# A change to a kernel

A Trainium2 kernel in raw Bass. Each change is traced through the code before it is run; then its result is given, and at the end why.

## The inputs

From the reference program:

~~~python
D_MODEL = 1024
BATCH = 1
SEQ = 1024
DEPTH = 1
DEC_BATCH = 8
DEC_SEQ = 4
PAST_LEN = 2048
PAGE_SIZE = 128
NORM_EPS = 1e-6
SSD_D_INNER = D_MODEL
SSD_HEAD_DIM = 64
SSD_N_HEADS = SSD_D_INNER // SSD_HEAD_DIM
SSD_N_GROUPS = 4
SSD_D_STATE = 128
SSD_CONV = 4
SSD_CHUNK = 128
SSD_CONV_DIM = SSD_D_INNER + 2 * SSD_N_GROUPS * SSD_D_STATE
ATT_WINDOWS = (128, 512, 2048)
ATT_DILATIONS = (1, 4, 16)
ATT_N_GROUPS = 3
ATT_HEADS = 8
ATT_HEAD_DIM = 64
ATT_WIDTH = ATT_HEADS * ATT_HEAD_DIM
ROPE_DIM = ATT_HEAD_DIM // 4
ROPE_THETA = 500000.0
MEM_LEN = 256
MEM_HEADS = 4
MEM_HEAD_DIM = 128
MEM_WIDTH = MEM_HEADS * MEM_HEAD_DIM
N_BRANCHES = 3
IN_SIZES = (SSD_D_INNER, SSD_CONV_DIM, SSD_N_HEADS, ATT_N_GROUPS * 3 * ATT_WIDTH, ATT_WIDTH, MEM_WIDTH, MEM_WIDTH, N_BRANCHES * D_MODEL)
D_IN_PROJ = sum(IN_SIZES)
NEG_INF = -1e30
kernel_name = 'hybrid_ssd_dilated_attn_decoder_step'
~~~

The reference program's inputs, by name, type and shape:

~~~text
x_prompt: float32 [1, 1024, 1024]
x_sample: float32 [8, 4, 1024]
mem_prompt: float32 [1, 256, 1024]
cache_win128_kv: float32 [8, 128, 2, 8, 64]
cache_win512_kv: float32 [8, 512, 2, 8, 64]
cache_win2048_kv: float32 [8, 2048, 2, 8, 64]
cache_mem_kv: float32 [8, 256, 2, 4, 128]
state_conv: float32 [8, 3, 2048]
state_ssm: float32 [8, 16, 64, 128]
norm_in_w: float32 [1024]
w_in: float32 [1024, 12304]
conv_w: float32 [4, 2048]
conv_b: float32 [2048]
dt_bias: float32 [16]
a_log: float32 [16]
d_skip: float32 [16]
ssd_norm_w: float32 [1024]
mem_norm_w: float32 [1024]
w_mem_kv: float32 [1024, 1024]
w_br_ssd: float32 [1024, 1024]
w_br_att: float32 [512, 1024]
w_br_mem: float32 [512, 1024]
w_out: float32 [1024, 1024]
norm_f_w: float32 [1024]
~~~

## The kernel

This version passes the check below. Parts that the changes do not touch are left out, as marked.

~~~python
from contextlib import ExitStack
import numpy as np
import concourse.bass as bass
from concourse import mybir
F32 = mybir.dt.float32
F32R = mybir.dt.float32r
ALU = mybir.AluOpType
ACT = mybir.ActivationFunctionType
AX = mybir.AxisListType.X
P = 128
D = 1024
KT8 = D // P
SEQ = 1024
NB = SEQ // P
BS, TS = 8, 4
NS = BS * TS
TOK = SEQ + NS
MEM = 256
HEADS, HD = 8, 64
AW = HEADS * HD
MH, MD = 4, 128
GROUPS = ((128, 1), (512, 4), (2048, 16))
NG = len(GROUPS)
SH, SP, SG, SN = 16, 64, 4, 128
# ... lines 25 to 33 left out
CW = 256
THIRD = TOK // 3
OROW = AW + 2 * HEADS
HROW = OROW // 2
HH = HEADS // 2
NFT = 48
FT_XBC, FT_GATE, FT_QMEM, FT_ZMEM = 0, 16, 40, 44
def constants():
    i = np.arange(P)
    ident = (i[:, None] == i[None, :]).astype(np.float32)
# ... lines 44 to 67 left out
    for half in range(2):
# ... lines 69 to 71 left out
        new.append(np.where(mine & (kt[None, :] <= t_of[:, None]), np.float32(0), neg))
        new.append(np.where(mine & (kt[None, :] == t_of[:, None]), np.float32(0), neg))
# ... lines 74 to 82 stand in the diff
        offset += a.shape[1]
    return np.ascontiguousarray(np.concatenate(list(parts.values()), 1), dtype=np.float32), at
# ... lines 85 to 89 left out
N_MEM_FILL, N_TAIL_FILL, N_SAMPLE_FILL = 8, 2, 9
# ... lines 91 to 94 left out
def plan():
    chunks, sched = [], []
# ... lines 97 to 107 left out
    def project(n):
        kind = chunks[n][0]
# ... lines 110 to 116 stand in the diff
                steps = steps[:4] + [("silu", n, 0)] + steps[4:] + [("silu", n, 1)]
        else:
            steps = [("tok", n, t) for t in range(NB + 1)]
        return steps
# ... lines 121 to 124 left out
    def beside(todo, fillers):
        steps = []
# ... lines 127 to 129 left out
    def heads_steps(qkv):
        steps, waiting = [], []
        for n in qkv:
            kind = chunks[n][0]
            for t in range(NB + 1):
                now = [waiting.pop(0)] if len(waiting) >= 3 or (kind == "v" and waiting) else []
                steps.append(now + [("tok", n, t)])
                if kind != "v" and t < NB:
                    waiting.append(("turn", n, t))
# ... lines 139 to 148 left out
    def spread(groups, steps):
        out, done = [], 0
        for i, g in enumerate(groups):
            out += g
            upto = len(steps) * (i + 1) // len(groups)
            for step in steps[done:upto]:
# ... lines 155 to 166 stand in the diff
            sched.insert(len(sched) - 4, ("dt_rows",))
    fillers = []
    def take(k):
        got = []
        for _ in range(k):
# ... lines 172 to 190 left out
    values = []
# ... lines 192 to 195 left out
    def gate_steps(k):
        steps = []
# ... lines 198 to 200 left out
    steps = gate_steps(N_SAMPLE_FILL)
# ... lines 202 to 222 left out
    steps = gate_steps(1)
    for i, x in enumerate([[("sod", 15)], [("soT", 5)], [("sout", 2)], [], [("ssd_setup",)], [("tail",)], [("ssd_dA",)]]):
        sched += x + steps[i]
    core = []
# ... lines 227 to 244 left out
    steps = []
# ... lines 246 to 256 left out
    for i in range(4):
        n = chunk("p2", 2 * i, "w_br_ssd", CW * i)
        sched += [("p2", n, f, j) for f in range(2) for j in range(3)] + [("split", n)]
    for i in range(4):
        n = chunk("out", i, "w_out", CW * i)
        sched += [("out", n, t) for t in range(NB + 1)] + [("split", n)]
# ... lines 263 to 272 stand in the diff
    n_chunks = len(chunks)
# ... lines 274 to 278 left out
    proj = {}
# ... lines 280 to 283 left out
    slot_of, slot_stores, turned = {}, [], {}
    for s in sched:
        if s[0] != "tok":
            continue
        _, n, t = s
        kind, detail = chunks[n][0], chunks[n][1]
        if kind == "mv" or (kind == "v" and t < NB):
            continue
        slot_of[s] = len(slot_of)
# ... lines 293 to 296 left out
        else:
            g = detail[0]
            stores = ((t == NB - 1), (t % 2), 1)[g]
        slot_stores.append(int(stores))
    for s in sched:
        if s[0] == "turn":
# ... lines 303 to 308 stand in the diff
            roped[s] = len(roped)
    stored_before = [[0] * 4]
    for c, k in enumerate(slot_stores):
# ... lines 312 to 332 left out
    proj_before, stored_feats, perm_at, np_ = {}, {}, {}, 0
    for s in sched:
        proj_before[s] = np_
        stored_feats[s] = len({x[1:3] for x in proj if x[0] == "feat" and proj[x] < np_})
        np_ += s in proj
        if s[0] == "perm":
# ... lines 339 to 346 stand in the diff
        def sb(stack, name, shape, dt=F32):
            return stack.enter_context(nc.sbuf_tensor(name, shape, dt))
        def dram(name, shape):
            return nc.dram_tensor(name, shape, F32, kind="Internal").ap()
        featT = dram("feat_T", [NFT, P, TOK])
        zrow = dram("z_rows", [TOK, D])
# ... lines 353 to 358 left out
        bank = [ctx.enter_context(nc.psum_tensor(f"bank{i}", [P, 512], F32)) for i in range(8)]
        con = sb(ctx, "con", [P, NCONST])
        def table(name):
            a, b = CONST_AT[name]
            return con[:, a:b]
        w_raw = sb(ctx, "w_raw", [P, KT8, CW])
        w_hi = sb(ctx, "w_hi", [P, 2, KT8, CW], F32R)
        w_lo = sb(ctx, "w_lo", [P, 2, KT8, CW], F32R)
        small = sb(ctx, "small", [P, 64])
        dtv = sb(ctx, "dtv", [P, 9 * SH])
        hrow = sb(ctx, "hrow", [P, 3, SH])
        stage = ExitStack()
        rows = sb(stage, "rows", [P, 4, CW])
        fraw_a = sb(stage, "fraw_a", [P, 3 + SEQ + BS * (TS + 3)])
        soft = sb(stage, "soft", [P, 2, 4, CW])
        softT = sb(stage, "softT", [P, 2, 4, 2, P])
        obuf = sb(stage, "obuf", [P, 2, OROW])
# ... lines 376 to 383 stand in the diff
        stage = ExitStack()
        rows_r = sb(stage, "rows_r", [P, 4 * CW], F32R)
        sb(stage, "below_soft_r", [P, 3 + SEQ + BS * (TS + 3)])
# ... lines 387 to 390 left out
        stage = ExitStack()
# ... lines 392 to 399 left out
        stage = ExitStack()
        yBh = sb(stage, "y_s_hi", [P, KT8, TOK], F32R)
        stage.close()
        stage = ExitStack()
        orows = sb(stage, "orows", [P, NB + 1, D])
        stage.close()
        stage = ExitStack()
        sb(stage, "front", [P, KT8 * TOK])
        fwide = sb(stage, "fstage", [P, 2, TOK + NS])
        fstage = fwide[:, :, 0:TOK]
        hTw = sb(stage, "hT_hi", [P, KT8, TOK + NS], F32R)
        hTh = hTw[:, :, 0:TOK]
        hTl = sb(stage, "hT_lo", [P, KT8, TOK], F32R)
# ... lines 413 to 418 left out
        KmT = sb(area, "KmT", [P, MH, MEM])
# ... lines 420 to 428 left out
        QT = sb(area, "QT", [P, 4, SEQ])
        KTt = sb(area, "KT", [P, 4, SEQ])
        V = sb(area, "V", [P, NB, AW])
# ... lines 432 to 509 left out
        s_const = sem("s_const")
# ... lines 511 to 521 left out
        s_pj = sem("s_pj")
        s_pjev = sem("s_pjev")
# ... lines 524 to 526 left out
        s_turned = sem("s_turned")
# ... lines 528 to 546 left out
        s_dte = sem("s_dte")
# ... lines 548 to 550 left out
        def wsrc(n):
            _, _, src, col = chunks[n]
# ... lines 553 to 557 left out
        def token_cols(buf, k, g, b):
            if g == 2 and PASSES[PASS_AT.get(2, 0)][1] == 4:
                lo = 2 * P * (b % 4) + b // 4
                return buf[:, k, lo:lo + 2 * P - 1:2]
            return buf[:, k, P * b:P * b + P]
        def kv_rows(g, b, kv, c0, n):
            out = outs[2 + g].rearrange("a t s h d -> (a t) s (h d)")[:, kv, c0:c0 + n]
            if g == 0:
                return [(0, P, out)] if b == NB - 1 else []
# ... lines 567 to 578 stand in the diff
                return dst[:, 0:SEQ].rearrange("p (e r n) -> p r e n", e=2, r=4)
            return dst[:, 0:SEQ].rearrange("p (r n) -> p r n", r=new if old == 1 else SEQ // old)
        def perm_in(i, src):
            old, new = PASSES[i]
            if old == 4 and new == 8:
                return src[:, 0:SEQ].rearrange("p (r n e) -> p r e n", e=2, r=4)
            return src[:, 0:SEQ].rearrange("p (n r) -> p r n", r=new if old == 1 else SEQ // old)
        def third_parts(u, j):
            lo, hi = THIRD * j, THIRD * j + THIRD
# ... lines 588 to 612 left out
        def norm_dst(i, hi, q):
            ks = slice(4 * q, 4 * q + 4)
# ... lines 615 to 618 left out
        def keys(a):
# ... lines 620 to 622 left out
            _, g, b, _ = u
# ... lines 624 to 629 left out
        for s in sched:
            if s in proj:
                last_of_chunk[s[1]] = s
        chunk_end = {n: proj[s] + 1 for n, s in last_of_chunk.items()}
        n_norm = 11
# ... lines 635 to 641 stand in the diff
        for s in sched:
            if s[0] != "tok":
                continue
            kind, detail = chunks[s[1]][0], chunks[s[1]][1]
            if kind == "mv":
# ... lines 647 to 697 left out
        s_par = sem("s_par")
# ... lines 699 to 743 left out
        s_prmh = sem("s_prmh")
        s_prml = sem("s_prml")
# ... lines 746 to 761 left out
        for n, (kind, b, g, t) in enumerate(sets):
# ... lines 763 to 769 left out
        def keys_evicted(eng, v):
            if on_act[v]:
# ... lines 772 to 778 stand in the diff
            return 16 * len(range(i, 2 * len(sets), NRING))
# ... lines 780 to 851 left out
        def _(sp):
# ... lines 853 to 857 left out
            for s in sched:
                if s[0] == "norm_a":
# ... lines 860 to 864 left out
                    if i == 0:
                        sp.dma_start(normw[:, 0, :], io["mem_norm_w"].partition_broadcast(P)).then_inc(s_const, 16)
                        sp.dma_start(con[:, 0:P], io["const"][:, 0:P]).then_inc(s_const, 16)
                    if i == 2:
                        sp.dma_start(normw[:, 1, :], io["norm_in_w"].partition_broadcast(P)).then_inc(s_x[2], 16)
# ... lines 870 to 877 stand in the diff
                        sp.wait_ge(s_wlo, n)
                    for i, src in enumerate(wsrc(n)):
# ... lines 880 to 890 left out
                elif s[0] == "sprep":
# ... lines 892 to 907 left out
                    if g == 0:
                        qz_stored(sp)
                        for h in range(MH):
                            sp.dma_start(mq[:, h, :], featT[FT_QMEM + h, :, SEQ:]).then_inc(s_spz, 16)
                            sp.dma_start(mzs[:, h, :], featT[FT_ZMEM + h, :, SEQ:]).then_inc(s_spz, 16)
                        sp.dma_start(zas[0:NS, :], zarow[SEQ:]).then_inc(s_spz, 16)
# ... lines 914 to 947 left out
                elif s[0] == "p1g":
                    _, ft, br = s
# ... lines 950 to 1014 left out
        def _(pool):
# ... lines 1016 to 1023 left out
            for s in sched:
# ... lines 1025 to 1141 left out
                elif s[0] == "ssd" and s[2] == 6:
                    c = s[1]
                    pool.wait_ge(s_dys, c + 1)
                    cols = slice(P * c, P * c + P) if c < NB else slice(SEQ, TOK)
# ... lines 1146 to 1176 left out
        def _(act):
            nchain = [0]
            def link(ins):
                nchain[0] += 1
                ins.then_inc(s_act, 1)
                act.wait_ge(s_act, nchain[0])
            def split_hi(n):
                act.wait_ge(s_w, 32 * (n + 1))
                if n >= 2:
                    act.wait_ge(s_pj, chunk_end[n - 2])
                act.activation(w_hi[:, n % 2, :, :], w_raw[:, :, :], ACT.Copy).then_inc(s_whi, 1)
            def value_hi(n):
# ... lines 1189 to 1192 left out
                act.activation(v_hi(n), kvring[:, q % NRING, :], ACT.Copy).then_inc(s_vh, 1)
            for s in sched:
                if s[0] == "norm_a":
                    i = s[1]
                    m = P if i < 10 else NS
                    act.wait_ge(s_x[i % 3], 16 * (i // 3 + 1) + 16 * (i % 3 == 2))
# ... lines 1199 to 1207 stand in the diff
                    for q in range(2):
                        src = bank[3 + 2 * (i % 2) + q][:, :].rearrange("p (k n) -> p k n", k=4)[:, :, 0:m]
                        act.activation(norm_dst(i, True, q), src, ACT.Copy).then_inc(s_hhi, 1)
                elif s[0] in ("split0", "split"):
                    n = s[1] if s[0] == "split0" else s[1] + 2
                    if n < n_chunks:
# ... lines 1214 to 1232 stand in the diff
                    psum = bank[u % 3][0:m, 0:CW]
                    func = ACT.Silu if kind in ("z", "za") else ACT.Copy
                    if kind == "mv":
                        dst = Vm[:, t, CW * detail:CW * detail + CW]
                    elif kind == "v" and t < NB:
                        g, half = detail
                        dst = V[:, t, CW * half:CW * half + CW]
# ... lines 1240 to 1245 left out
                    else:
                        c = slot_of[s]
                        dst = rows[0:m, c % 4, :]
                        if c >= 4:
                            if c - 4 in turn_of_slot:
                                act.wait_ge(s_turn, turn_of_slot[c - 4] + 1)
                            if stored_before[c][c % 4]:
                                act.wait_ge(s_row[c % 4], 16 * stored_before[c][c % 4])
                    act.wait_ge(s_pj, u + 1)
                    act.activation(dst, psum, func).then_inc(s_pjev, 1)
                elif s[0] == "feat":
                    _, n, f, j = s
# ... lines 1258 to 1274 left out
                    act.wait_ge(s_pj, u + 1)
                    if conv:
                        fraw = fraw_of(conv_no[(n, f)])
                        if j < 2:
                            act.activation(fraw[:, 3 + THIRD * j:3 + THIRD * j + THIRD], psum, ACT.Copy).then_inc(s_pjev, 1)
                        else:
                            k0 = SEQ - 2 * THIRD
                            act.activation(fraw[:, 3 + 2 * THIRD:3 + SEQ], psum[:, 0:k0], ACT.Copy)
                            act.activation(fraw[:, 3 + SEQ:].rearrange("p (b t) -> p b t", t=TS + 3)[:, :, 3:],
                                           psum[:, k0:].rearrange("p (b t) -> p b t", t=TS), ACT.Copy).then_inc(s_pjev, 1)
                    else:
                        func = ACT.Copy if ft in raw_gates or FT_QMEM <= ft < FT_ZMEM else (ACT.Sigmoid if ft < FT_QMEM else ACT.Silu)
                        for c0, c1, to in third_parts(u, j):
                            dst = kept(ft) if ft >= FT_QMEM else fstage[:, k % 2, :]
                            ins = act.activation(dst[:, to], psum[:, c0:c1], func)
                        ins.then_inc(s_pjev, 1)
                elif s[0] == "perm":
                    act.wait_ge(s_pj, proj_before[s])
                    for j in range(2):
# ... lines 1294 to 1303 stand in the diff
                    k = feat_no[(s[1], s[2])]
                    act.wait_ge(s_conv, conv_no[(s[1], s[2])] + 1)
                    act.activation(fstage[:, k % 2, :], fstage[:, k % 2, :], ACT.Silu).then_inc(s_silu, 1)
# ... lines 1307 to 1321 left out
                elif s[0] == "ptrans":
# ... lines 1323 to 1327 left out
                    act.activation(softT[:, a % 2, 0:2, 0:kb, :],
                                   bank[5][:, 0:2 * kb * P].rearrange("p (h k n) -> p h k n", h=2, k=kb), ACT.Copy).then_inc(s_ptA, 1)
# ... lines 1330 to 1333 left out
                elif s[0] == "mturn":
# ... lines 1335 to 1338 left out
                    act.activation(mst[:, b % 2, :], bank[3 + b % 2][:, :], ACT.Copy).then_inc(s_mge, 1)
                elif s[0] == "sprep":
# ... lines 1341 to 1346 left out
                    else:
                        act.activation(qS[0:NS, g - 1, :], qkS[:, 0, :], ACT.Copy).then_inc(s_qsh, 1)
                    act.wait_ge(s_snp, g + 1)
                    act.activation(sTn[:, g, :], bank[7][0:NS, 0:256], ACT.Copy).then_inc(s_snc, 1)
# ... lines 1351 to 1470 left out
                elif s[0] == "ssd_st":
                    act.wait_ge(s_eo, BS)
                    act.activation(yoT[:, :, :], bank[7][:, 0:KT8 * NS].rearrange("p (i n) -> p i n", i=KT8), ACT.Copy).then_inc(s_ec, 1)
# ... lines 1474 to 1478 left out
                elif s[0] == "tail":
                    late_free(act)
                    act.wait_ge(s_szt, 2)
                    for i in range(4):
                        act.activation(Lflat[0:35, 512 * i:512 * i + 512], bank[3 + i][0:35, :], ACT.Copy).then_inc(s_tle, 1)
                elif s[0] == "p2":
                    _, n, f, j = s
# ... lines 1486 to 1491 left out
                    act.activation(mTh[:, ft, THIRD * j:THIRD * j + THIRD], yraw2[:, THIRD * j:THIRD * j + THIRD], ACT.Copy).then_inc(s_mh, 1)
                elif s[0] == "out" and chunks[s[1]][1] == 3:
# ... lines 1494 to 1498 left out
                    act.activation(osq[0:m, :], orows[0:m, t, :], ACT.Square, accum_out=small[0:m, 44 + t:45 + t]).then_inc(s_sq, 1)
                    act.wait_ge(s_var, n_norm + NB + 1 + t + 1)
                    act.activation(small[0:m, 44 + t:45 + t], small[0:m, 44 + t:45 + t], ACT.Sqrt).then_inc(s_rstd, 1)
        @block.vector
        def _(dve):
            nchain = [0]
            def link(ins):
                nchain[0] += 1
                ins.then_inc(s_dve, 1)
                dve.wait_ge(s_dve, nchain[0])
            def split_lo(n):
                dve.wait_ge(s_whi, n + 1)
                dve.tensor_tensor(w_lo[:, n % 2, :, :], w_raw[:, :, :], w_hi[:, n % 2, :, :].bitcast(F32),
                                  ALU.subtract).then_inc(s_wlo, 1)
            def value_lo(n):
                q = len(sets) + n
                dve.wait_ge(s_vh, n + 2)
                dve.tensor_tensor(v_lo(n), kvring[:, q % NRING, :], v_hi(n).bitcast(F32), ALU.subtract).then_inc(s_vl, 1)
            zero_col = table("diag")[:, 0:1]
            where = [(g, tok) for _, g, tok in key_prod.values()]
            def sum_heads(x):
                g, tok = where[x]
                dve.wait_ge(s_km, x + 1)
                dve.tensor_reduce(sT[:, g, 8 * tok:8 * tok + 8], prod[:, x % 2, :].rearrange("p (h d) -> p h d", h=HEADS),
# ... lines 1523 to 1541 stand in the diff
                        dve.wait_ge(s_hhi, 2 * i + q + 1)
                        src = bank[3 + 2 * (i % 2) + q][:, :].rearrange("p (k n) -> p k n", k=4)[:, :, 0:m]
# ... lines 1544 to 1556 stand in the diff
                    dve.wait_ge(s_dtp, 1)
# ... lines 1558 to 1560 left out
                elif s[0] == "tok" and chunks[s[1]][0] in ("q", "k"):
                    _, n, t = s
# ... lines 1563 to 1566 left out
                    at = 3 * NB if t == NB else g * NB + t
                    cc = table("rope")[0:m, 32 * at:32 * at + 16].unsqueeze(1).broadcast_to([m, 4, 16])
                    ss = table("rope")[0:m, 32 * at + 16:32 * at + 32].unsqueeze(1).broadcast_to([m, 4, 16])
                    tmp = small[0:m, 0:64].rearrange("p (h d) -> p h d", h=4)
                    dve.wait_ge(s_pjev, proj[s] + 1)
                    if roped[s]:
                        dve.wait_ge(s_rope, roped[s])
                    dve.tensor_tensor(tmp[:, :, 0:8], x[:, :, 8:16], ss[:, :, 0:8], ALU.mult)
# ... lines 1575 to 1588 stand in the diff
                                qz_stored(dve)
                            dve.wait_ge(s_pv, half_free(g, half))
                        dst = (QT if kind == "q" else KTt)[:, 2 * half:2 * half + 2, P * t:P * t + P]
                    dve.wait_ge(s_turn, v + 1)
                    dve.tensor_copy(dst, src).then_inc(s_turned, 1)
                elif s[0] == "perm":
# ... lines 1595 to 1604 stand in the diff
                    k = feat_no[(s[1], s[2])]
                    ft = chunks[s[1]][1] + s[2]
                    dve.wait_ge(s_pjev, proj[s] + 1)
# ... lines 1608 to 1627 left out
                elif s[0] == "scores":
                    a = s[1]
                    kb, mask, _ = keys(a)
# ... lines 1631 to 1635 left out
                    for j in range(2):
                        src = bank[3 + j][:, :].rearrange("p (h n) -> p h n", h=2)[:, :, 0:w]
                        dst = soft[:, slot, j::2, 0:w]
# ... lines 1639 to 2015 left out
                elif s[0] == "ssd_sd":
                    b = s[1]
                    if b + 1 < BS:
                        if b >= 1:
                            dve.wait_ge(s_es, b)
                        dve.tensor_scalar(btb(b + 1), btok[0:NS, :], table("same_b")[0:NS, b + 1:b + 2], None, ALU.mult).then_inc(s_eb, 1)
# ... lines 2022 to 2028 left out
                elif s[0] == "out":
                    _, n, t = s
                    x, u = out_no[s], proj[s]
                    m = P if t < NB else NS
                    dve.wait_ge(s_pj, u + 1)
# ... lines 2034 to 2045 left out
        def _(pe):
            ident = table("ident")
            pe.wait_ge(s_const, 32)
            def bank_free(u):
                if u >= 3:
                    pe.wait_ge(s_pjev, u - 2)
            def three(out, xh, xl, wh, wl, nk, signal=None):
                for k in range(nk):
                    pe.matmul(out, xh(k), wh(k), start=(k == 0), stop=False)
# ... lines 2055 to 2072 stand in the diff
                    if i >= 2:
                        pe.wait_ge(s_hlo, 2 * i - 2)
                    for k in range(KT8):
                        ins = pe.transpose(bank[3 + 2 * (i % 2) + k // 4][:, P * (k % 4):P * (k % 4) + m],
                                           xin[0:m, i % 3, P * k:P * k + P], ident[0:m, 0:m])
                    ins.then_inc(s_xt, 1)
# ... lines 2079 to 2085 stand in the diff
                        ins = pe.transpose(bank[4][:, 24 * f:24 * f + 24], src, ident[0:24, 0:24])
# ... lines 2087 to 2101 stand in the diff
                    slot = n % 2
                    u = proj[s]
# ... lines 2104 to 2113 stand in the diff
                        m = P if t < NB else NS
                        if kind in ("mk", "mv"):
                            pe.wait_ge(s_hlo, 4)
                            xh = lambda k: memTh[:, k, P * t:P * t + P]
# ... lines 2118 to 2142 stand in the diff
                    v = turned[s]
# ... lines 2144 to 2158 stand in the diff
                    u = units[a]
                    kb, _, b0 = keys(a)
                    if a >= 1:
                        pe.wait_ge(s_msk, a)
                    if u[0] == "mem":
# ... lines 2164 to 2177 stand in the diff
                                            QT[r:r + 64, i, P * b:P * b + P], KTt[r:r + 64, i, P * b0:P * (b0 + kb)],
# ... lines 2179 to 2195 left out
                elif s[0] == "pv":
                    a = s[1]
                    u = units[a]
                    kb, _, b0 = keys(a)
# ... lines 2200 to 2211 left out
                    else:
                        _, g, b, half = u
                        if a == first_att[g, half]:
                            pe.wait_ge(s_pjev, max(v for s_, v in proj.items() if chunks[s_[1]][:2] == ("v", (g, half))) + 1)
# ... lines 2216 to 2253 left out
                elif s[0] == "skey" and s[1] in key_prod:
                    x, g, tok = key_prod[s[1]]
# ... lines 2256 to 2520 left out
~~~

## The check

Each version is built for the chip and then run in the instruction-level simulator with its race detector on. The run must end, and the outputs must be finite and agree with the reference within bounds. A version can fail by a data race, a semaphore race, a deadlock, NaN or inf, wrong values, a read of memory that it has not written, or a refusal by the build. The simulator fills memory that was never written with NaN and refuses most reads of bytes that still belong to an earlier tile.

## Change 1, to the kernel above

~~~diff
--- before.py
+++ after.py
@@ -74,9 +74,10 @@
     eq = lambda x, n: (x[:, None] == np.arange(n)[None, :]).astype(np.float32)
     head_att, tok_att = eq(i % HEADS, HEADS), eq(TS * (i // 64) + i // HEADS % TS, NS // 4)
     head_mem, tok_mem = eq(i % MH, MH), eq(TS * (i // 32) + i % 16 // MH, NS // 2)
+    twice = eq(i % SH, SH)
     parts = dict(ident=ident, prev=prev, diag=diag, two=two, upper=upper, rope=rope, upper_s=upper_s,
                  same_b=same_b, same_s=same_s, ones=ones, old=old, new=np.concatenate(new, 1),
-                 head_att=head_att, tok_att=tok_att, head_mem=head_mem, tok_mem=tok_mem)
+                 head_att=head_att, tok_att=tok_att, head_mem=head_mem, tok_mem=tok_mem, twice=twice)
     at, offset = {}, 0
     for name, a in parts.items():
         at[name] = (offset, offset + a.shape[1])
@@ -110,7 +111,7 @@
         if kind in ("mk", "mv"):
             steps = [("tok", n, t) for t in range(MEM // P)]
             if kind == "mk":
-                steps = [steps[0], steps[1], ("turn", n, 0), ("turn", n, 1)]
+                steps = [steps[0], steps[1], ("turn", n, 0)]
         elif kind == "feat":
             steps = [("feat", n, f, j) for f in range(2) for j in range(3)]
             if chunks[n][1] < FT_GATE:
@@ -155,12 +156,19 @@
                 out += step
             done = upto
         return out
-    A, B, T, turn = (lambda i: ("norm_a", i)), (lambda i: ("norm_b", i)), (lambda n, t: ("tok", n, t)), (lambda n, t: ("turn", n, t))
     k0, k1, v0, v1 = mem_chunks
-    sched += [A(0), A(1), B(0), A(2), B(1), ("split0", 0), A(3), B(2), A(4), B(3), T(k0, 0), ("split0", 1), A(5), B(4), T(k0, 1)]
-    sched += [A(6), B(5), turn(k0, 0), turn(k0, 1), T(k1, 0), A(7), B(6), T(k1, 1), ("split", k0), A(8), B(7)]
-    sched += [turn(k1, 0), turn(k1, 1), A(9), B(8), T(v0, 0), ("split", k1), A(10), B(9), ("dt_w",), T(v0, 1), B(10)]
-    sched += [("dt",), T(v1, 0), ("split", v0), T(v1, 1), ("split", v1)]
+    def row_step(i):
+        return [("norm_v", i)] + [("norm_h", i - 1)] * (i >= 1) + [("norm_a", i + 1)] * (i < 10) + [("norm_l", i - 2)] * (i >= 2) + [("norm_x", i)]
+    T, E, turn = (lambda n, t: ("tok", n, t)), (lambda n, t: ("mem_out", n, t)), (lambda n: ("turn", n, 0))
+    L = lambda n: ("low", n)
+    between = {2: [("load0", 0)], 3: [("split0", 0)], 4: [("low0", 0), ("load0", 1), T(k0, 0)], 5: [T(k0, 1), E(k0, 0), ("split0", 1)],
+               6: [("low0", 1), E(k0, 1), T(k1, 0)], 7: [turn(k0), T(k1, 1), E(k1, 0)], 8: [E(k1, 1), ("turned", k0), ("split", k0)],
+               9: [L(k0), ("dt_w",), T(v0, 0), turn(k1)],
+               10: [("norm_h", 10), ("norm_l", 9), ("norm_l", 10), ("turned", k1), T(v0, 1), E(v0, 0), ("split", k1), L(k1), E(v0, 1)]}
+    sched += [("norm_a", 0)]
+    for i in range(11):
+        sched += row_step(i) + between.get(i, [])
+    sched += [T(v1, 0), T(v1, 1), E(v1, 0), ("split", v0), L(v0), ("dt",), E(v1, 1), ("split", v1), L(v1), ("dt_out",)]
     for n in qm + zm:
         sched += project(n) + [("split", n)]
         if n == qm[0]:
@@ -263,10 +271,11 @@
     for s in [s for s in sched if s[0] == "silu" and s[2] == 1]:
         i = sched.index(s)
         sched.insert(i + 3, sched.pop(i))
-    for s in [s for s in sched if s[0] == "split"]:
+    for s in [s for s in sched if s[0] == "split" and ("low", s[1]) not in sched]:
         i = sched.index(s)
         later = [k for k in range(i + 1, min(i + 16, len(sched))) if sched[k][0] == "pv" or sched[k][0] == "ssd" and sched[k][2] == 3]
-        sched.insert((later[0] if later else i) + 1, ("low", s[1]))
+        at = (later[0] if later else i) + 1
+        sched.insert(at + (sched[at][0] == "turn" if at < len(sched) else 0), ("low", s[1]))
     return chunks, sched, units, sets, values, part_end
 def build_program(nc, io, outs):
     chunks, sched, units, sets, values, part_end = plan()
@@ -303,6 +312,7 @@
             turned[s] = len(turned)
     pair = {s for s in sched if s[0] == "tok" and s[2] == NB and chunks[s[1]][0] in "qkv"}
     turn_of_slot = {slot_of[("tok", s[1], s[2])]: v for s, v in turned.items()}
+    turn_of_slot.update({slot_of[("tok", s[1], 1)]: v for s, v in turned.items() if chunks[s[1]][0] == "mk"})
     roped = {}
     for s in sched:
         if s[0] == "tok" and chunks[s[1]][0] in ("q", "k"):
@@ -339,8 +349,10 @@
             perm_at[s[1]] = np_
     assert sorted(perm_at) == list(range(len(PASSES)))
     first_after_perm = {next(s for s in sched if s in proj and proj[s] == at): i for i, at in perm_at.items()}
-    def place_of(u, k):
-        return (k - sum(u >= at for at in perm_at.values()) % 2) % KT8
+    def place_hi(u, k):
+        return ((k - 1) % 6 if k < 6 else 13 - k) if u >= perm_at[0] else k
+    def place_lo(u, k):
+        return (k - 1) % KT8 if u >= perm_at[0] else k
     with ExitStack() as ctx:
         def sem(name):
             return ctx.enter_context(nc.semaphore(name))
@@ -376,8 +388,7 @@
         nmax = sb(stage, "nmax", [P, 2, 4])
         mstat = sb(stage, "mstat", [P, 2, 12])
         wdt_raw = sb(stage, "wdt_raw", [P, KT8, SH])
-        wdt_hi = sb(stage, "wdt_hi", [P, KT8, SH], F32R)
-        wdt_lo = sb(stage, "wdt_lo", [P, KT8, SH], F32R)
+        wdt = sb(stage, "wdt", [P, KT8, 2, SH], F32R)
         convw = sb(stage, "convw", [P, 80])
         cstate = sb(stage, "cstate", [P, 16, 24])
         stage.close()
@@ -567,12 +578,9 @@
             if g == 1:
                 return [(0, P, out.rearrange("(i r) c -> r i c", r=4)[b // 2])] if b % 2 else []
             return [(0, P, out.rearrange("(i r) c -> r i c", r=8)[b])]
-        def perm_pairs(i, buf, spare):
-            at = range(KT8) if i % 2 == 0 else range(KT8 - 1, -1, -1)
-            steps = [(buf[:, a, :], buf[:, b, :].bitcast(F32)) for a, b in zip(at, at[1:])]
-            return steps + [(buf[:, at[-1], :], spare)]
-        def perm_from(i):
-            return 0 if i % 2 == 0 else KT8 - 1
+        def perm_pairs(buf, lo, hi, spare):
+            steps = [(buf[:, a, :], buf[:, a + 1, :].bitcast(F32)) for a in range(lo, hi - 1)]
+            return steps + [(buf[:, hi - 1, :], spare)]
         def perm_out(i, dst):
             old, new = PASSES[i]
             if old == 4 and new == 8:
@@ -635,7 +643,7 @@
         norms_before, turns_before, scored_before, nn, nt, ns = {}, {}, {}, 0, 0, 0
         for s in sched:
             norms_before[s], turns_before[s], scored_before[s] = nn, nt, ns
-            nn += s[0] == "norm_b"
+            nn += s[0] == "norm_x"
             nt += s[0] == "turn"
             ns += s[0] == "scores"
         v_stores_before, v_stores_total = {}, 0
@@ -772,7 +780,7 @@
                 eng.wait_ge(s_skA, sum(on_act[:v + 1]))
             else:
                 eng.wait_ge(s_skD, v + 1 - sum(on_act[:v + 1]))
-        dt_cols = fraw_a[0:SH, 3:3 + TOK]
+        dt_cols = fraw_a[0:2 * SH, 3:3 + TOK]
         def fraw_of(c):
             return fraw_a if c % 2 == 0 else fraw_b
         def kv_loads(i):
@@ -870,8 +878,8 @@
                     if i == 7:
                         sp.dma_start(wdt_raw[:, :, :], io["w_in"][:, C_DT:C_DT + SH].rearrange("(k p) n -> p k n", p=P)).then_inc(s_par, 16)
                         sp.dma_start(con[:, P:], io["const"][:, P:]).then_inc(s_par, 16)
-                elif s[0] in ("split0", "split"):
-                    n = s[1] if s[0] == "split0" else s[1] + 2
+                elif s[0] in ("load0", "split"):
+                    n = s[1] if s[0] == "load0" else s[1] + 2
                     if n >= n_chunks:
                         continue
                     if n >= 1:
@@ -1199,9 +1207,12 @@
                     if i >= 1:
                         act.wait_ge(s_sq, i)
                     act.activation(xsq[0:m, :], xin[0:m, i % 3, :], ACT.Square, accum_out=small[0:m, i:i + 1]).then_inc(s_sq, 1)
+                elif s[0] == "norm_v":
+                    i = s[1]
+                    m = P if i < 10 else NS
                     act.wait_ge(s_var, i + 1)
                     act.activation(small[0:m, i:i + 1], small[0:m, i:i + 1], ACT.Sqrt).then_inc(s_rstd, 1)
-                elif s[0] == "norm_b":
+                elif s[0] == "norm_h":
                     i = s[1]
                     m = P if i < 10 else NS
                     act.wait_ge(s_xt, i + 1)
@@ -1214,19 +1225,20 @@
                         split_hi(n)
                 elif s[0] == "dt_w":
                     act.wait_ge(s_par, 32)
-                    act.activation(wdt_hi[:, :, :], wdt_raw[:, :, :], ACT.Copy).then_inc(s_dte, 1)
-                elif s[0] == "dt":
+                    act.activation(wdt[:, :, 0, :], wdt_raw[:, :, :], ACT.Copy).then_inc(s_dte, 1)
+                elif s[0] == "dt_out":
                     act.wait_ge(s_dtp, 3)
                     for j in range(3):
-                        ins = act.activation(dt_cols[:, THIRD * j:THIRD * j + THIRD], bank[(3, 5, 6)[j]][0:SH, 0:THIRD], ACT.Copy)
+                        ins = act.activation(dt_cols[:, THIRD * j:THIRD * j + THIRD], bank[(3, 5, 6)[j]][0:2 * SH, 0:THIRD], ACT.Copy)
                     ins.then_inc(s_dte, 1)
                 elif s[0] == "dt_rows":
                     act.wait_ge(s_dtp, 4)
                     act.wait_ge(s_dve, 2)
                     act.activation(dtv[:, 0:P], bank[3][:, 0:P], ACT.Copy)
                     act.activation(dtv[0:NS, P:], bank[3][0:NS, P:P + SH], ACT.Copy).then_inc(s_dte, 1)
-                elif s[0] == "tok":
+                elif s[0] == "mem_out" or s[0] == "tok" and chunks[s[1]][0] not in ("mk", "mv"):
                     _, n, t = s
+                    s = ("tok", n, t)
                     kind, detail = chunks[n][0], chunks[n][1]
                     u = proj[s]
                     m = P if t < NB else 2 * NS if s in pair else NS
@@ -1294,10 +1306,10 @@
                         act.wait_ge(s_fst[j], feat_done_stores(stored_feats[s] + 1 - j))
                     if s[1] == 0:
                         act.wait_ge(s_hlo, 2 * n_norm)
-                    link(act.activation(fwide[:, 0, :], hTw[:, perm_from(s[1]), :].bitcast(F32), ACT.Copy))
-                    for j, (dst, src) in enumerate(perm_pairs(s[1], hTw, fwide[:, 0, :])):
-                        if s[1] or j:
-                            act.wait_ge(s_prmh, KT8 * s[1] + j)
+                    link(act.activation(fwide[:, 0, :], hTw[:, 0, :].bitcast(F32), ACT.Copy))
+                    for j, (dst, src) in enumerate(perm_pairs(hTw, 0, 6, fwide[:, 0, :])):
+                        if j:
+                            act.wait_ge(s_prmh, j)
                         act.activation(perm_out(s[1], dst), perm_in(s[1], src), ACT.Copy)
                         act.activation(dst[:, SEQ:], src[:, SEQ:], ACT.Copy).then_inc(s_prmh, 1)
                 elif s[0] == "silu":
@@ -1523,19 +1535,24 @@
                                   AX, ALU.add).then_inc(s_kr, 1)
             link(dve.memset(fraw_a[:, 0:3], 0.0))
             link(dve.memset(dtv[:, P:], 0.0))
-            dve.wait_ge(s_const, 32)
             for s in sched:
-                if s[0] == "norm_a":
+                if s[0] == "norm_v":
                     i = s[1]
                     m = P if i < 10 else NS
                     r = small[0:m, i:i + 1]
                     dve.wait_ge(s_sq, i + 1)
                     link(dve.tensor_scalar(r, r, 1.0 / D, EPS, ALU.mult, ALU.add))
                     dve.reciprocal(r, r).then_inc(s_var, 1)
+                elif s[0] == "norm_x":
+                    i = s[1]
+                    m = P if i < 10 else NS
+                    r = small[0:m, i:i + 1]
+                    if i == 0:
+                        dve.wait_ge(s_const, 32)
                     dve.wait_ge(s_rstd, i + 1)
                     x = xin[0:m, i % 3, :]
                     dve.scalar_tensor_tensor(x, x, r, normw[0:m, 0 if i < 2 else 1, :], ALU.mult, ALU.mult).then_inc(s_xn, 1)
-                elif s[0] == "norm_b":
+                elif s[0] == "norm_l":
                     i = s[1]
                     m = P if i < 10 else NS
                     for q in range(2):
@@ -1544,13 +1561,13 @@
                         if i == 10:
                             dve.tensor_tensor(hTw[:, 4 * q:4 * q + 4, TOK:], src, norm_dst(i, True, q).bitcast(F32), ALU.subtract)
                         dve.tensor_tensor(norm_dst(i, False, q), src, norm_dst(i, True, q).bitcast(F32), ALU.subtract).then_inc(s_hlo, 1)
-                elif s[0] in ("split0", "low"):
-                    n = s[1] if s[0] == "split0" else s[1] + 2
+                elif s[0] in ("low0", "low"):
+                    n = s[1] if s[0] == "low0" else s[1] + 2
                     if n < n_chunks:
                         split_lo(n)
                 elif s[0] == "dt_w":
                     dve.wait_ge(s_dte, 1)
-                    dve.tensor_tensor(wdt_lo[:, :, :], wdt_raw[:, :, :], wdt_hi[:, :, :].bitcast(F32), ALU.subtract)
+                    dve.tensor_tensor(wdt[:, :, 1, :], wdt_raw[:, :, :], wdt[:, :, 0, :].bitcast(F32), ALU.subtract)
                 elif s[0] == "dt":
                     dve.wait_ge(s_xn, n_norm)
                     dve.memset(fraw_b[:, 0:3], 0.0)
@@ -1575,14 +1592,16 @@
                     link(dve.tensor_tensor(tmp[:, :, 8:16], x[:, :, 0:8], ss[:, :, 8:16], ALU.mult))
                     link(dve.tensor_tensor(x[:, :, 0:16], x[:, :, 0:16], cc, ALU.mult))
                     dve.tensor_tensor(x[:, :, 0:16], x[:, :, 0:16], tmp, ALU.add).then_inc(s_rope, 1)
-                elif s[0] == "turn":
+                elif s[0] == "turned" or s[0] == "turn" and chunks[s[1]][0] != "mk":
+                    s = ("turn", s[1], s[2] if s[0] == "turn" else 0)
                     _, n, t = s
                     v = turned[s]
                     kind, detail = chunks[n][0], chunks[n][1]
-                    src = bank[7 if kind == "mk" else 3][:, 0:CW].rearrange("p (i n) -> p i n", i=2)
                     if kind == "mk":
-                        dst = KmT[:, 2 * detail:2 * detail + 2, P * t:P * t + P]
-                    else:
+                        src = bank[7][:, :].rearrange("p (t i n) -> p i t n", t=2, i=2)
+                        dst = KmT[:, 2 * detail:2 * detail + 2, :].rearrange("p i (t n) -> p i t n", t=2)
+                    else:
+                        src = bank[3][:, 0:CW].rearrange("p (i n) -> p i n", i=2)
                         g, half = detail
                         if t == 0:
                             if (g, half) == (0, 0):
@@ -1595,10 +1614,16 @@
                     dve.wait_ge(s_pj, proj_before[s])
                     for j in range(2):
                         dve.wait_ge(s_fst[j], feat_done_stores(stored_feats[s] + 1 - j))
-                    link(dve.tensor_copy(fstage[:, 1, :], hTl[:, perm_from(s[1]), :].bitcast(F32)))
-                    for j, (dst, src) in enumerate(perm_pairs(s[1], hTl, fstage[:, 1, :])):
-                        if s[1] or j:
-                            dve.wait_ge(s_prml, KT8 * s[1] + j)
+                    link(dve.tensor_copy(fstage[:, 1, :], hTl[:, 0, :].bitcast(F32)))
+                    for j, (dst, src) in enumerate(perm_pairs(hTl, 0, KT8, fstage[:, 1, :])):
+                        if j:
+                            dve.wait_ge(s_prml, j)
+                        dve.tensor_copy(perm_out(s[1], dst), perm_in(s[1], src))
+                        dve.tensor_copy(dst[:, SEQ:], src[:, SEQ:]).then_inc(s_prml, 1)
+                    dve.wait_ge(s_prml, KT8)
+                    link(dve.tensor_copy(fwide[:, 1, :], hTw[:, 6, :].bitcast(F32)))
+                    for j, (dst, src) in enumerate(perm_pairs(hTw, 6, KT8, fwide[:, 1, :])):
+                        dve.wait_ge(s_prml, KT8 + j)
                         dve.tensor_copy(perm_out(s[1], dst), perm_in(s[1], src))
                         dve.tensor_copy(dst[:, SEQ:], src[:, SEQ:]).then_inc(s_prml, 1)
                 elif s[0] == "feat" and s[3] == 2 and is_conv[(s[1], s[2])]:
@@ -2055,18 +2080,38 @@
                     pe.matmul(out, xh(k), wl(k), start=False, stop=False)
                     ins = pe.matmul(out, xl(k), wh(k), start=False, stop=(k == nk - 1))
                 return ins
-            def perm_done(i):
-                pe.wait_ge(s_prmh, KT8 * (i + 1))
-                pe.wait_ge(s_prml, KT8 * (i + 1))
+            def perm_done(k):
+                if k < 6:
+                    pe.wait_ge(s_prmh, (k - 1) % 6 + 1)
+                    pe.wait_ge(s_prml, (k - 1) % KT8 + 1)
+                else:
+                    pe.wait_ge(s_prml, KT8 + 8 - k)
+            def blocks_behind_perm(steps):
+                n = steps[0][1]
+                for x in steps:
+                    bank_free(proj[x])
+                ks = (1, 2, 3, 4, 5, 7, 6, 0)
+                for k in ks:
+                    perm_done(k)
+                    for _, _, t in steps:
+                        u = proj["tok", n, t]
+                        g = chunks[n][1][0]
+                        xh, xl = token_cols(hTh, place_hi(u, k), g, t), token_cols(hTl, place_lo(u, k), g, t)
+                        out = bank[u % 3][:, 0:CW]
+                        pe.matmul(out, xh, w_hi[:, n % 2, k, :], start=(k == ks[0]), stop=False)
+                        pe.matmul(out, xh, w_lo[:, n % 2, k, :], start=False, stop=False)
+                        ins = pe.matmul(out, xl, w_hi[:, n % 2, k, :], start=False, stop=(k == ks[-1]))
+                        if k == ks[-1]:
+                            ins.then_inc(s_pj, 1)
             def sample_off(b):
                 pe.wait_ge(s_ec, b + 1)
                 for i in range(8):
                     ins = pe.matmul(bank[7][:, NS * i + TS * b:NS * i + TS * b + TS], sprev(b)[:, P * i:P * i + P],
                                     xcs[:, 12 + i // 2, TS * b:TS * b + TS], start=True, stop=True)
                 ins.then_inc(s_eo, 1)
-            started = set()
+            started, early = set(), []
             for s in sched:
-                if s[0] == "norm_b":
+                if s[0] == "norm_x":
                     i = s[1]
                     m = P if i < 10 else NS
                     pe.wait_ge(s_xn, i + 1)
@@ -2079,7 +2124,7 @@
                 elif s[0] == "dt":
                     pe.wait_ge(s_hlo, 2 * n_norm)
                     pe.wait_ge(s_cv, 16 * 9)
-                    pe.wait_ge(s_turned, 4)
+                    pe.wait_ge(s_turned, 2)
                     pe.transpose(bank[7][:, 0:80], obuf[0:80, 0, 0:P], ident[0:80, 0:80]).then_inc(s_dtp, 1)
                     for f in range(16):
                         src = softT[0:24, f // 8, 2 * (f // 4 % 2):2 * (f // 4 % 2) + 2, :, :].rearrange("p a b n -> p (a b) n")[:, f % 4, :]
@@ -2087,15 +2132,15 @@
                     ins.then_inc(s_dtp, 1)
                     for j in range(3):
                         cols = slice(THIRD * j, THIRD * j + THIRD)
-                        ins = three(bank[(3, 5, 6)[j]][0:SH, 0:THIRD],
-                                    lambda k: wdt_hi[:, k, :], lambda k: wdt_lo[:, k, :],
-                                    lambda k: hTh[:, k, cols], lambda k: hTl[:, k, cols], KT8)
+                        for k in range(KT8):
+                            pe.matmul(bank[(3, 5, 6)[j]][0:2 * SH, 0:THIRD], wdt[:, k, :, :], hTh[:, k, cols], start=(k == 0), stop=False)
+                            ins = pe.matmul(bank[(3, 5, 6)[j]][0:2 * SH, 0:THIRD], wdt[:, k, :, :], hTl[:, k, cols], start=False, stop=(k == KT8 - 1))
                     ins.then_inc(s_dtp, 1)
                 elif s[0] == "dt_rows":
                     pe.wait_ge(s_dte, 2)
                     for t in range(NB + 1):
                         m = P if t < NB else NS
-                        ins = pe.transpose(bank[3][0:m, SH * t:SH * t + SH], dt_cols[:, P * t:P * t + m], ident[0:SH, 0:SH])
+                        ins = pe.matmul(bank[3][0:m, SH * t:SH * t + SH], dt_cols[:, P * t:P * t + m], table("twice")[0:2 * SH, :], start=True, stop=True)
                     ins.then_inc(s_dtp, 1)
                 elif s[0] in ("tok", "feat"):
                     n = s[1]
@@ -2104,10 +2149,13 @@
                     if n not in started:
                         started.add(n)
                         pe.wait_ge(s_wlo, n + 1)
+                    if s in first_after_perm:
+                        early = [("tok", n, t) for t in range(3)]
+                        blocks_behind_perm(early)
+                    if s in early:
+                        continue
                     bank_free(u)
-                    if s in first_after_perm:
-                        perm_done(first_after_perm[s])
-                    at = lambda k: place_of(u, k)
+                    hi, lo = (lambda k: place_hi(u, k)), (lambda k: place_lo(u, k))
                     if s[0] == "tok":
                         t = s[2]
                         kind, detail = chunks[n][0], chunks[n][1]
@@ -2118,25 +2166,25 @@
                             xl = lambda k: memTl[:, k, P * t:P * t + P]
                         elif s in pair:
                             for k in range(KT8):
-                                both = hTw[:, at(k), SEQ:TOK + NS]
+                                both = hTw[:, hi(k), SEQ:TOK + NS]
                                 pe.matmul(bank[u % 3][0:2 * NS, 0:CW], both, w_hi[:, slot, k, :], start=(k == 0), stop=False)
                                 ins = pe.matmul(bank[u % 3][0:2 * NS, 0:CW], both, w_lo[:, slot, k, :], start=False, stop=(k == KT8 - 1))
                             ins.then_inc(s_pj, 1)
                             continue
                         elif t == NB:
-                            xh = lambda k: hTh[:, at(k), SEQ:TOK]
-                            xl = lambda k: hTl[:, at(k), SEQ:TOK]
+                            xh = lambda k: hTh[:, hi(k), SEQ:TOK]
+                            xl = lambda k: hTl[:, lo(k), SEQ:TOK]
                         else:
                             g = detail[0] if kind in "qkv" else 0
-                            xh = lambda k: token_cols(hTh, at(k), g, t)
-                            xl = lambda k: token_cols(hTl, at(k), g, t)
+                            xh = lambda k: token_cols(hTh, hi(k), g, t)
+                            xl = lambda k: token_cols(hTl, lo(k), g, t)
                         ins = three(bank[u % 3][0:m, 0:CW], xh, xl,
                                     lambda k: w_hi[:, slot, k, :], lambda k: w_lo[:, slot, k, :], KT8)
                     else:
                         f, j = s[2], s[3]
                         ins = three(bank[u % 3][:, 0:THIRD],
                                     lambda k: w_hi[:, slot, k, P * f:P * f + P], lambda k: w_lo[:, slot, k, P * f:P * f + P],
-                                    lambda k: hTh[:, at(k), THIRD * j:THIRD * j + THIRD], lambda k: hTl[:, at(k), THIRD * j:THIRD * j + THIRD], KT8)
+                                    lambda k: hTh[:, hi(k), THIRD * j:THIRD * j + THIRD], lambda k: hTl[:, lo(k), THIRD * j:THIRD * j + THIRD], KT8)
                     ins.then_inc(s_pj, 1)
                 elif s[0] == "turn":
                     _, n, t = s
@@ -2144,15 +2192,16 @@
                     c = slot_of[("tok", n, t)]
                     kind = chunks[n][0]
                     if kind == "mk":
-                        pe.wait_ge(s_pjev, proj[("tok", n, t)] + 1)
+                        pe.wait_ge(s_pjev, proj[("tok", n, 1)] + 1)
                     else:
                         pe.wait_ge(s_rope, roped[("tok", n, t)] + 1)
                         if scored_before[s]:
                             pe.wait_ge(s_msk3, scored_before[s])
                     if v >= 1:
                         pe.wait_ge(s_turned, v)
-                    for i in range(2):
-                        ins = pe.transpose(bank[7 if kind == "mk" else 3][:, P * i:P * i + P], rows[:, c % 4, P * i:P * i + P], ident)
+                    for i in range(4 if kind == "mk" else 2):
+                        at = (c + i // 2) % 4
+                        ins = pe.transpose(bank[7 if kind == "mk" else 3][:, P * i:P * i + P], rows[:, at, P * (i % 2):P * (i % 2) + P], ident)
                     ins.then_inc(s_turn, 1)
                 elif s[0] == "scores":
                     a = s[1]
@@ -2164,14 +2213,14 @@
                         t = u[1]
                         if a == 0:
                             pe.wait_ge(s_pjev, max(v for x, v in proj.items() if x[0] == "feat" and chunks[x[1]][1] >= FT_QMEM) + 1)
-                            pe.wait_ge(s_turned, 4)
+                            pe.wait_ge(s_turned, 2)
                             pe.wait_ge(s_dte, 3)
                         for h in range(4):
                             ins = pe.matmul(bank[3 + h % 2][:, CW * (h // 2):CW * (h // 2) + CW],
                                             qmem[:, h, P * t:P * t + P], KmT[:, h, :], start=True, stop=True)
                     else:
                         _, g, b, half = u
-                        pe.wait_ge(s_turned, max(turns_before[s], 4 + (2 * g + half + 1) * 2 * NB))
+                        pe.wait_ge(s_turned, max(turns_before[s], 2 + (2 * g + half + 1) * 2 * NB))
                         for h in range(4):
                             i, r = 2 * half + h // 2, 64 * (h % 2)
                             ins = pe.matmul(bank[3 + h % 2][:, CW * (h // 2):CW * (h // 2) + kb * P],
~~~

### Trace

1. The hunks, in order.
- `twice` table [128,16] joins `con`.
- `project`: one turn per mk chunk.
- Front schedule rebuilt from norm_a/v/x/h/l, load0, low0, mem_out, turned, dt_out.
- `low` insertion skips chunks that already have one and steps past a turn.
- `turn_of_slot` gains the slot of (mk, t=1).
- `place_hi`, `place_lo` replace `place_of`.
- `wdt` [P,8,2,16] replaces `wdt_hi`, `wdt_lo`.
- `perm_pairs` takes a range; `norms_before` counts norm_x.
- `dt_cols` spans 32 partitions; SP loads `w_raw` at load0.
- ACT: norm split, dt_w, dt_out, mem_out, perm of hTw places 0..5 (`s_prmh`).
- DVE: norm split, `s_const` wait moved, low0, `turned` from bank 7, perm of hTl and of hTw 6..7 through `fwide[:, 1]` (`s_prml`).
- PE: `perm_done(k)`, `blocks_behind_perm`, dt matmuls into banks 3, 5, 6, dt_rows matmul, four-block turn, `s_turned` counts 4 to 2.

2. Norm chain, `row_step(i)`: norm_v(i), norm_h(i-1), norm_a(i+1), norm_l(i-2), norm_x(i). Can it stall? At i=2 PE waits `s_hlo >= 2`; norm_l(0) stands in row 2 on DVE and needs `s_hhi >= 2` from norm_h(0) in row 1. At i=10 PE waits 18, reached by norm_l(8) in row 10. `between[10]` adds norm_l(9) and (10), total 22 = `2 * n_norm`. Banks 3+2*(i%2) are rewritten only after `s_hlo >= 2i-2`, which implies both readers are done. SP's waits before reloading `xin` (lines 860 to 864) are left out.

3. `s_const`. DVE now waits 32 only at norm_x(0), its first read of `normw`; earlier DVE work touches `small` alone. Closed by `if i == 0: dve.wait_ge(s_const, 32)`.

4. Weights. load0(1) waits `s_wlo >= 1`, and low0(0) precedes it in row 4. split(k0) in row 8 loads chunk 2 after `s_wlo >= 2` (row 6). `split_hi(2)` waits `s_pj >= chunk_end[0]` = 2, met by T(k0,1). `split_lo` inherits that through `s_whi`. T(v0,0) needs `s_wlo >= 3` from L(k0), just before it; T(v1,0) needs 4 from L(k1). split(v1) needs 5 from L(v0). Every wait has an earlier producer.

5. Projections u = 0..7 and evictions. Order of E steps is k0,0 / k0,1 / k1,0 / k1,1 / v0,0 / v0,1 / v1,0 / v1,1, so `s_pjev` counts in u order. T(k1,1), u=3, waits `s_pjev >= 1` (row 5); T(v1,1), u=7, waits 5, from E(v0,0). All earlier in the schedule.

6. Turns. v=0: c=0, `at` = 0,0,1,1, bank 7 columns t*256 + i*128, waiting `s_pjev >= 2`. The source `p (t i n) -> p i t n` matches the destination `p i (t n)`; both are [128,2,2,128]. v=1 waits `s_turned >= 1`. Slots 1 and 3 map to turns 0 and 1 through the `update`, so row reuse at c=5 and c=7 waits on `s_turn`. Two mk turns give the new constant 2, and attention turns start at v=2. Consistent.

7. Places after perm. `perm_pairs(hTw,0,6)`: place a gets a+1 for a<5, place 5 gets old 0, so k sits at (k-1)%6. For 6..8: place 6 gets 7, place 7 gets old 6, which is 13-k. `perm_done(7)` waits `s_prml >= 9`, `perm_done(6)` waits 10, covering hTl places 6 and 5 too; `perm_done(0)` waits `s_prmh >= 6`, `s_prml >= 8`. The spare `fwide[:, 1]` is rewritten after `s_prml >= KT8`. Width 1088 holds on both sides of `dst[:, SEQ:]`. DVE wrote `hTw[..., TOK:]` without its own increment, but many DVE instructions intervene. The new code serves only one pass; `PASSES` is left out, though `PASSES[PASS_AT.get(2, 0)]` fits a single entry. `blocks_behind_perm` keeps three groups in three distinct banks after `bank_free` for each.

8. dt arithmetic. Rows 0..15 hold hi·(hi+lo), rows 16..31 lo·(hi+lo); `twice[0:32]` has a one at i%16 and sums them. `wdt[:, k, :, :]` is 32 contiguous columns, output 32 partitions by 352 columns, inside one bank. Both operands are F32R; the dt_rows matmul takes two F32 SBUF operands. `twice` arrives by the `s_par` load; ACT waited `s_par >= 32` at dt_w and PE waits `s_dte >= 2` after it.

9. Who orders DVE's write of `wdt[:, :, 1, :]` before PE reads it? The write has no increment. DVE order: L(k0), dt_w, row 10, norm_l(9), norm_l(10). PE waits `s_hlo >= 22`, raised by later DVE instructions; the Trainium skill, "PSUM — Partial Sum Buffer", states the VectorE queue is strict FIFO. The edge exists.

10. dt banks against earlier readers. Banks 3, 4 were last read by norm 10 and banks 5, 6 by norm 9: covered by `s_hlo >= 22`. Bank 7 was last read by turned(k1): `s_turned >= 2`. ACT's dt_out reads 3, 5, 6 after `s_dtp >= 3`; DVE's dt branch reads after `s_dtp >= 1`, lines 1558 to 1560 left out; banks 7 and 4 are the ones PE filled for it, apart from ACT's.

11. `dt_cols` against the neighbours of dt_out on ACT. `dt_cols` is `fraw_a[0:32, 3:3+TOK]`. dt_rows is inserted four from the end after chunk qm[0], still behind dt_out, and waits `s_dte >= 2`; counts run dt_w 1, dt_out 2, dt_rows 3. `act.wait_ge(s_dve, 2)` is met at the start. The PE read of `fraw_a` precedes `s_dtp >= 4`, which ACT waits before any conv write to it.

12. Does E(v1,1), standing behind dt, meet an unordered reader? It writes `Vm` from bank 1; the next user of bank 1, u=10, waits `s_pjev >= 8`. Memory scores wait for a later `s_pjev` value. Covered.

13. ACT split of norm_a and norm_v. Square(i+1) writes `xsq` after `s_sq >= i+1`; Sqrt waits `s_var`. The accumulator `small[:, i]` flows ACT, DVE, ACT, DVE by `s_sq`, `s_var`, `s_rstd`. The printed part shows no consumer of `norms_before`; norm_x stands earlier than norm_b did.

14. DVE perm reading hTw place 6. ACT wrote it in norm_h; DVE waited `s_hhi` up to 22 in norm_l(10). PE readers are done by `s_pj >= proj_before`. ACT touches places 0..5 and `fwide[:, 0]` only, so the engines are disjoint. Space grows by 64 bytes per partition in `con`; `wdt` equals the two it replaces.

15. Weighing. No printed line leaves an unordered access, a stalled wait or a wrong index. The riskiest new access is PE's read of hTw places 6 and 7 inside `blocks_behind_perm` while DVE permutes, closed by `pe.wait_ge(s_prml, KT8 + 8 - k)`. Remaining risk lies in unprinted waits of the front. The forecast is that this version passes.

Verdict before the run: it passes the check (chance of passing: 62 in 100).

### Result

The version passed the check. It also gave the right result on a Trainium2 chip.

## Why change 1 passed

A near version failed with a data race:

~~~text
RaceCondition: Single-core race (core 0)
READ(wdt) without proper synchronization with prior op WRITE(wdt) which is Activation instruction #54, but this READ is only synchronized with Activation instructions through #53.
Prior Instruction I-1758 : ACT Activation wait:S[s_par]>=32 out=[dt.float32r@wdt_set:[[256, 128], [32, 8], [1, 16]]] in=[dt.float32@wdt_raw_set:[[128, 128], [1, 128]], 0, 1, 0] func=ActivationFunctionType.Copy  update:S[s_dte]++1
[cut]
~~~

From that version to this one:

~~~diff
--- before.py
+++ after.py
@@ -164,6 +164,6 @@
     between = {2: [("load0", 0)], 3: [("split0", 0)], 4: [("low0", 0), ("load0", 1), T(k0, 0)], 5: [T(k0, 1), E(k0, 0), ("split0", 1)],
                6: [("low0", 1), E(k0, 1), T(k1, 0)], 7: [turn(k0), T(k1, 1), E(k1, 0)], 8: [E(k1, 1), ("turned", k0), ("split", k0)],
-               9: [L(k0), T(v0, 0), turn(k1)],
-               10: [("norm_h", 10), ("norm_l", 9), ("norm_l", 10), ("turned", k1), T(v0, 1), E(v0, 0), ("split", k1), L(k1), ("dt_w",), E(v0, 1)]}
+               9: [L(k0), ("dt_w",), T(v0, 0), turn(k1)],
+               10: [("norm_h", 10), ("norm_l", 9), ("norm_l", 10), ("turned", k1), T(v0, 1), E(v0, 0), ("split", k1), L(k1), E(v0, 1)]}
     sched += [("norm_a", 0)]
     for i in range(11):
~~~

The place most open to a break is PE's `dt` step reading `wdt`, which two engines write in `dt_w`. PE waits on `s_hlo`, `s_cv` and `s_turned` there, never on `s_dte`, and DVE's write of `wdt[:, :, 1, :]` carries no increment. The rule comes from the message: here PE's read of `wdt` needs a chain of waits that reaches the writing instruction.

The line that keeps it right is `9: [L(k0), ("dt_w",), T(v0, 0), turn(k1)]`. ACT's copy raises `s_dte`, DVE passes `dve.wait_ge(s_dte, 1)` and writes the low half, then runs `norm_l` 9 and 10, whose increments bring `s_hlo` to 22. `pe.wait_ge(s_hlo, 2 * n_norm)` therefore follows both writes.

The near version put `("dt_w",)` behind `L(k1)` in row 10, after `("norm_l", 10)` and `("turned", k1)`. PE's latest link to ACT was then `pe.wait_ge(s_wlo, n + 1)` for `v1`, reached through `split_hi` of `("split", k1)`. Counting the printed ACT instructions up to there (11 Square, 11 Sqrt, 22 `norm_h` copies, 5 `mem_out` evictions, 4 `split_hi`) makes it #53, directly before the `wdt` copy #54 (I-1758) in the message. The printed part does not name the reader; `wdt` has two readers in the code, and DVE's read waits on `s_dte`, which leaves the `dt` matmul. On a chip that matmul could read unfinished weights (not run).

The trace in hindsight. The forecast was right. Step 9 decided it: it placed `dt_w` before `norm_l` 9 and 10 and closed the read with `s_hlo >= 22`. It named only DVE's write; the ACT copy in the message is covered by the same chain through `dve.wait_ge(s_dte, 1)`. Step 15 ranked `blocks_behind_perm` as riskiest; the near run points at `wdt`. Step 3 is false in one detail: before `norm_x(0)` DVE also runs the memsets of `fraw_a[:, 0:3]` and `dtv[:, P:]`, so its earlier work does not touch `small` alone; neither memset reads what `s_const` guards, and the conclusion stands. Steps 2, 7 and 10 rested on left-out lines (reload waits for `xin`, `PASSES`, DVE's `dt` body). Step 7 closed `hTw[..., TOK:]` on intervening instructions, where the `then_inc(s_hlo, 1)` right behind it serves. The pass in the check and the right result on the chip settle those doubts for these runs.

To carry over. When a step is moved in a raw Bass schedule and its output reaches a reader that waits only on another step's semaphore, check that every writer still stands before the increment that the reader waits for, following the chain back across each engine.
